# A change to a kernel

A Trainium2 kernel in raw Bass. Each change is traced through the code before it is run; then its result is given, and at the end why.

## The inputs

From the reference program:

~~~python
D_MODEL = 1024
BATCH = 1
SEQ = 1024
DEPTH = 2
DEC_BATCH = 8
DEC_SEQ = 16
PAST_LEN = 256
CHUNK = 64
QBLOCK = 128
RMS_EPS = 1e-6
NEG_BIG = -1e30
RWKV_HEADS = 8
RWKV_HEAD_DIM = 64
RWKV_WIDTH = RWKV_HEADS * RWKV_HEAD_DIM
DECAY_LORA = 64
AAA_LORA = 64
RWKV_SHIFT_WIDTH = 3 * RWKV_WIDTH + DECAY_LORA + AAA_LORA
GN_EPS = 64e-5
MLA_HEADS = 8
MLA_NOPE = 64
MLA_ROPE = 32
MLA_V = 64
MLA_Q_LORA = 384
MLA_KV_LORA = 256
MLA_WIDTH = MLA_HEADS * MLA_V
ROPE_THETA = 10000.0
SB_HEADS = 8
SB_HEAD_DIM = 64
SB_WIDTH = SB_HEADS * SB_HEAD_DIM
N_BRANCH = 3
IN_SIZES = (RWKV_SHIFT_WIDTH, RWKV_WIDTH, MLA_Q_LORA, MLA_KV_LORA, MLA_ROPE, MLA_WIDTH,
            SB_WIDTH, SB_WIDTH, SB_WIDTH, SB_WIDTH, N_BRANCH * D_MODEL)
D_IN = (RWKV_SHIFT_WIDTH + RWKV_WIDTH + MLA_Q_LORA + MLA_KV_LORA + MLA_ROPE + MLA_WIDTH
        + 4 * SB_WIDTH + N_BRANCH * D_MODEL)
RWKV_SIZES = (RWKV_WIDTH, RWKV_WIDTH, RWKV_WIDTH, DECAY_LORA, AAA_LORA)
~~~

The reference program's inputs, by name, type and shape:

~~~text
x_prompt: float32 [1, 1024, 1024]
x_sample: float32 [8, 16, 1024]
state_rwkv_wkv: float32 [2, 8, 8, 64, 64]
state_rwkv_shift: float32 [2, 8, 1, 1664]
cache_mla_ckv: float32 [2, 8, 256, 256]
cache_mla_krope: float32 [2, 8, 256, 32]
cache_sb_k: float32 [2, 8, 256, 8, 64]
cache_sb_v: float32 [2, 8, 256, 8, 64]
c_prompt: float32 [1, 1024]
c_sample: float32 [8, 1024]
w_ada: float32 [2, 1024, 3072]
b_ada: float32 [2, 3072]
norm_g: float32 [2, 1024]
w_in: float32 [2, 1024, 8480]
rwkv_mu: float32 [2, 1664]
rwkv_w0: float32 [2, 512]
rwkv_w_up: float32 [2, 64, 512]
rwkv_a0: float32 [2, 512]
rwkv_a_up: float32 [2, 64, 512]
rwkv_k_k: float32 [2, 512]
rwkv_k_a: float32 [2, 512]
rwkv_r_k: float32 [2, 512]
rwkv_gn_g: float32 [2, 512]
rwkv_gn_b: float32 [2, 512]
w_br_rwkv: float32 [2, 512, 1024]
mla_q_norm: float32 [2, 384]
mla_w_uq: float32 [2, 384, 768]
mla_kv_norm: float32 [2, 256]
mla_w_ukv: float32 [2, 256, 1024]
mla_qn_nope: float32 [2, 64]
mla_qn_rope: float32 [2, 32]
mla_kn_nope: float32 [2, 64]
mla_kn_rope: float32 [2, 32]
w_br_mla: float32 [2, 512, 1024]
w_br_sb: float32 [2, 512, 1024]
w_out: float32 [2, 1024, 1024]
~~~

## The kernel

This version passes the check below. Parts that the changes do not touch are left out, as marked.

~~~python
from contextlib import ExitStack, contextmanager
from dataclasses import dataclass
import numpy as np
import concourse.bass as bass
from concourse import mybir
ALU = mybir.AluOpType
ACT = mybir.ActivationFunctionType
AX = mybir.AxisListType
F32 = mybir.dt.float32
P = 128
D = 1024
KD = D // P
# ... lines 13 to 15 left out
TS = 16
PAST = 256
T = TP + NB * TS
NT = T // P
NPT = TP // P
TG = 384
NTG = T // TG
# ... lines 23 to 26 left out
QK = 96
# ... lines 28 to 30 left out
PADW = 1 + TP + NB * (TS + 1)
# ... lines 32 to 47 left out
def shape_constants():
# ... lines 49 to 59 left out
    in_chunk, at = row % 64, np.arange(64)[None]
# ... lines 61 to 82 left out
        self.eng, self.own, self.n = eng, own, {}
# ... lines 84 to 116 left out
def build(nc, A, O, only=None):
    with ExitStack() as ctx:
        def sbt(name, shape, dt=F32):
            return ctx.enter_context(nc.sbuf_tensor(name, shape, dt))
        S = Stages(nc)
        y_tail = nc.alloc_semaphore("y_tail_stored")
        ps = ctx.enter_context(nc.psum_tensor("banks", [P, 8, 512], F32))
# ... lines 124 to 136 left out
        with S.stage("consts_loaded", "c_loaded", "tanh_done", "silu_done", "cT_ready", "vec") as (block, sb, (consts_loaded, c_loaded, tanh_done, silu_done, cT_ready, vec)):
# ... lines 138 to 144 left out
            def _(act):
                act.wait_ge(c_loaded, 16)
                nc.scalar.activation(th[:, :], c[:, :], ACT.Tanh, scale=0.5).then_inc(tanh_done, 1)
# ... lines 148 to 163 left out
        for l in range(LAYERS):
            x_in = x_rows(A["x_prompt"], A["x_sample"]) if l == 0 else x_rows(O["y_prompt"], O["y_sample"])
            with ExitStack() as early:
                def keep(name, shape):
                    return early.enter_context(nc.sbuf_tensor(f"{name}_{S.k}", shape, F32))
                E = EarlyTiles(par=[keep(f"parameters{i}", [P, 14]) for i in range(2)], kT=keep("k_shifted", [P, T]), w=[keep(f"w_piece{i}", [P, KD, P]) for i in range(2)],
# ... lines 170 to 188 left out
def modulation(nc, S, A, l, ps, con, gates, x_state, hT, cT, E):
    ident = con("ident")
    V, ACTE, mm = nc.vector, nc.scalar, nc.tensor.matmul
# ... lines 192 to 195 left out
    with S.stage(*names) as (block, sb, (b_loaded, bg_loaded, gates_stored, w0_loaded, w1_loaded, w2_loaded, w3_loaded, x0_loaded, x1_loaded, x2_loaded, lora_loaded, shift_loaded, first_loaded,
# ... lines 197 to 201 left out
        w_lora, pad, d, mu = sb("w_lora_in", [P, KD, P]), sb("lora_padded", [P, PADW]), sb("lora_difference", [P, T]), sb("lora_mu", [P, 1])
# ... lines 203 to 208 left out
        ss = sb("sum_squares", [P, NT])
        xn = [sb(f"xn{i}", [P, D]) for i in range(2)]
        @block.sync
        def _(sp):
# ... lines 213 to 226 left out
            sp.dma_start(mu[:, :], A["mu_lora"][l]).then_inc(shift_loaded, 16)
            sp.dma_start(seqs(pad[:, 1 + TP:PADW])[:, :, 0], A["shift0"][l, 12], allow_slow_non_contiguous=True).then_inc(shift_loaded, 16)
# ... lines 229 to 232 left out
            count = load_first(sp, A, l, con, E, None, 0, first_loaded)
            sp.wait_ge(rows_copied, 4)
            sp.dma_start(gates, gate[:, :, :]).then_inc(gates_stored, 16)
            sp.wait_ge(first_loaded, count)
# ... lines 237 to 286 left out
        def _(act):
            own = InOrder(act, act_own)
            for q in range(3):
# ... lines 290 to 292 left out
                ACTE.activation(ss[:, 3 * q:3 * q + 3], ss[:, 3 * q:3 * q + 3], ACT.Sqrt, scale=1.0 / D, bias=con("eps")[:, 0:1]).then_inc(roots_done, 1)
                act.wait_ge(rstd_done, q + 1)
                for i in range(3 * q, 3 * q + 3):
                    if i >= 2:
                        act.wait_ge(x_turned, i - 1)
                    ACTE.activation(xn[i % 2][:, :], X[:, i, :], ACT.Copy, scale=ss[:, i:i + 1]).then_inc(xn_done, 1)
            act.wait_ge(modT_copied, 1)
            act.wait_ge(turned_copied, NT)
            for k in range(KD // 2, KD):
                ACTE.activation(hT[:, k, 0:TP], hT[:, k, 0:TP], ACT.Identity, scale=scaleT[:, k, 0:1], bias=shiftT[:, k, 0:1]).then_inc(act_scaled, 1)
            def evacuate(n):
                act.wait_ge(projected, n + 1)
                for a, part_s, b in pad_parts(n):
                    src = ps[:, 2 + n, a]
# ... lines 307 to 311 left out
            def row(j):
                act.wait_ge(rows_ready, j + 1)
                ACTE.activation(gate[:, j // 2, 512 * (j % 2):512 * (j % 2) + 512], ps[:, (5, 6, 7, 2)[j], :], ACT.Copy).then_inc(rows_copied, 1)
# ... lines 315 to 320 left out
            for n, c in ((1, slice(0, 2 * TG)), (2, slice(2 * TG, T))):
                act.wait_ge(shifted, n)
                ACTE.activation(E.lora[0:64, c], E.lora[0:64, c], ACT.Tanh)
        @block.vector
        def _(dve):
# ... lines 326 to 332 left out
            for q in range(3):
                dve.wait_ge(roots_done, q + 1)
                V.reciprocal(ss[:, 3 * q:3 * q + 3], ss[:, 3 * q:3 * q + 3]).then_inc(rstd_done, 1)
# ... lines 336 to 374 left out
def seqs(ap):
    return ap.rearrange("p (b t) -> p b t", t=TS + 1)
# ... lines 377 to 416 left out
def load_first(sp, A, l, con, R, h, nx, sem, tails=0, store_tail=None):
    n = 0
    if nx is not None:
        for dst, src in ((R.wl[:, :], A["w_lora"][l, nx]), (R.w[0][:, :, :], A["w_cols"][l, G_K + nx]), (R.w[1][:, :, :], A["w_cols"][l, G_R + nx])):
            sp.dma_start(dst, src).then_inc(sem, 16)
# ... lines 422 to 426 left out
        for dst, src in ((R.kT[:, :], con("reset")), (R.par[nx % 2][:, 0:10], A["rw_par"][l, nx])):
            sp.dma_start(dst, src).then_inc(sem, 16)
# ... lines 429 to 453 left out
def rwkv_solve(nc, S, A, l, ps, con, yg, T_, h, nx, tails):
    ident = con("ident")
    V, mm = nc.vector, nc.tensor.matmul
    RW, BK, vT, WS = T_.RW[h % 2], T_.BK, T_.vT, T_.WS
    TM, SI, SS, Z = T_.TM, T_.SI, T_.SS, T_.Z
    names = ("rows_ready", "rows_copied", "scores_ready", "sc_masked", "masked", "akv_ready", "akv_copied", "power_ready", "power_copied",
             "e_ready", "e_added", "xg_ready", "xg_copied", "q_ready", "q_added", "w_rows", "w_ready", "w_copied", "scores_read", "first_loaded", "tail_rooted", "tail_normed", "tail_turned", "tail_gated", "vec", "act_own")
    with S.stage(*names) as (block, sb, (rows_ready, rows_copied, scores_ready, sc_masked, masked, akv_ready, akv_copied, power_ready, power_copied,
                                         e_ready, e_added, xg_ready, xg_copied, q_ready, q_added, w_rows, w_ready, w_copied, scores_read, first_loaded, tail_rooted, tail_normed, tail_turned, tail_gated, vec, act_own)):
        KA = [sb(f"scores_ka{s}", [P, 2, 64]) for s in range(2)]
        PW = [[sb(f"power1_{s}", [P, 2, P]) for s in range(2)], [sb("power2", [P, 2, P])] * 2, [sb("power4", [P, 2, P])] * 2]
# ... lines 465 to 473 left out
        tail, before = h >= 1, h - 1
# ... lines 475 to 626 left out
        def _(act):
            copy = nc.scalar.activation
            def rows(i):
# ... lines 630 to 635 left out
                copy(TM[:, i, 0:3, :].rearrange("p q n -> p (q n)"), ps[:, 3, P:4 * P], ACT.Copy).then_inc(rows_copied, 1)
            def power(i, n):
# ... lines 638 to 640 left out
                dst, w = (PW[n + 1][0], 2 * P) if n < 2 else (P8, P)
# ... lines 642 to 659 left out
            def w(i):
# ... lines 661 to 663 left out
                if i == NPT:
                    copy(WS[:, :], ps[:, 2, 0:P], ACT.Copy).then_inc(w_copied, 1)
                else:
                    copy(RW[:, i, 2:6:3, :], ps[:, 2, 0:P].rearrange("p (s n) -> p s n", s=2), ACT.Copy).then_inc(w_copied, 1)
            if tail:
                sg, own = T_.st[:, 2 * first_row:2 * end_row], InOrder(act, act_own)
                own(copy(sg, sg, ACT.Ln, scale=1.0 / 64, bias=con("eps")[:, 1:2]))
                copy(sg, sg, ACT.Exp, scale=-0.5).then_inc(tail_rooted, 1)
# ... lines 672 to 682 left out
        def _(dve):
# ... lines 684 to 686 left out
            def mask(i, k):
# ... lines 688 to 695 left out
                elif k == 1:
                    for r, rc in enumerate(HALVES):
                        src = ps[rc, 0:2, 0:2 * P].rearrange("p h (q s n) -> p h q s n", q=2, s=2)[:, :, :, 1, :]
                        if i == NPT:
                            dst = SS[rc, :, :].rearrange("p h (q n) -> p h q n", q=2)[:, :, :, 64 * r:64 * r + 64]
                        else:
                            dst = SI[rc, i, :, :].rearrange("p h (q n) -> p h q n", q=2)
                            if r == 0:
                                dst = dst[:, :, ::-1, :]
                        tri = con("tri16" if i == NPT else "tri64")[rc].unsqueeze(1).unsqueeze(1).broadcast_to([64, 2, 2, 64])
                        last = V.tensor_tensor(dst, src, tri, ALU.mult)
# ... lines 707 to 766 left out
                solved(i - 1, 6)
                inverse(i, 1)
                mask(i + 1, 2)
                mask(i + 1, 3)
                inverse(i, 2)
                mask(i + 1, 4)
                solved(i - 1, 7)
                mask(i + 1, 1)
# ... lines 775 to 786 stand in the diff
    end = KD * (n + 1) - GATE_LEAD
    return -1 if end <= 0 else min(NCK, -(-end // (GATE_MID + GATE_END)) - 1)
def rwkv_fused(nc, S, A, O, l, ps, con, hT, yg, zg, ahead, R, h, nx):
    ident = con("ident")
    V, ACTE = nc.vector, nc.scalar
# ... lines 792 to 814 stand in the diff
        kT, rT, aT = R.kT, sb("r_shifted", [P, T]), sb("a_gate", [P, T])
        if prep:
            wl, sh = R.wl, R.sh
            raw = [sb(f"raw{j}", [P, T]) for j in range(2)]
            last_rows = sb("last_rows", [P, 3, 1 + NB])
            um = sb("mu_times_raw", [P, PADW])
            par, pend = R.par[nx % 2], R.pend[nx % 2]
            nRW, BK, vT = R.RW[nx % 2], R.BK, R.vT
# ... lines 823 to 825 left out
        if scan:
            RW, TM, SI, SS, Z = R.RW[h % 2], R.TM, R.SI, R.SS, R.Z
# ... lines 828 to 831 left out
            SD = sb("state_decayed", [P, P])
            U = sb("u_rows_sample", [P, P])
            wide = [sb(f"by_sequence{i}", [P, NB, 64]) for i in range(4)]
            y0 = sb("y_from_state", [P, P])
            st = R.st
            sq = wide[0]
            out = kT
        def span(q):
# ... lines 840 to 845 stand in the diff
        @block.sync
        def _(sp):
            if not scan:
                sp.dma_start(O["shift_p"][l, 12], R.ends[:, 0:1]).then_inc(ends_stored, 16)
                sp.dma_start(O["shift_s"][l, 12], R.ends[:, 1:]).then_inc(ends_stored, 16)
            if prep:
                sp.wait_ge(fill_ready, FILL_AT["k", 2] + 1)
                sp.dma_start(w[0][:, :, :], A["w_cols"][l, G_V + nx]).then_inc(w0_loaded, 16)
                sp.wait_ge(fill_ready, FILL_AT["r", 2] + 1)
                sp.dma_start(w[1][:, :, :], A["w_cols"][l, G_ZA + nx]).then_inc(w1_loaded, 16)
                for x, kind in enumerate("krv"):
                    j = mu_of[kind]
                    sp.wait_ge(shifted, x + 1)
                    sp.dma_start(O["shift_p"][l, 4 * j + nx], last_rows[:, j, 0:1]).then_inc(shift_stored, 16)
                    sp.dma_start(O["shift_s"][l, 4 * j + nx], last_rows[:, j, 1:]).then_inc(shift_stored, 16)
            else:
                sp.dma_start(ahead[:, :].rearrange("p (k n) -> p k n", k=2), A["w_lat"][l, :, 0:2]).then_inc(ahead_loaded, 16)
            if scan:
# ... lines 864 to 868 left out
                if not prep:
                    for i in range(2):
                        sp.wait_ge(g_made, NTG * (i + 1))
                        sp.dma_start(zg[i], t[i][:, :]).then_inc(g_stored, 16)
                sp.wait_ge(s_scaled, NCK + 2)
# ... lines 874 to 877 left out
                sp.dma_start(yg[0, h, :, span(2)], out[:, span(2)]).then_inc(R.y_tail if prep else y_stored, 16)
                if not prep:
# ... lines 880 to 882 left out
                sp.wait_ge(y_stored, 32 if prep else 64)
                if not prep:
                    sp.wait_ge(g_stored, 32)
                    sp.wait_ge(ahead_loaded, 16)
            if prep:
                sp.wait_ge(shift_stored, 96)
# ... lines 889 to 891 left out
        def _(pool):
# ... lines 893 to 895 left out
            if scan:
                pool.wait_ge(z_sigmoid, 1)
                G.tensor_tensor(R.zs[h % 2][:, :], R.zs[h % 2][:, :], t[2][:, :], ALU.mult).then_inc(z_gated, 1)
            for n in range(NCK):
                if scan and n + 1 < NCK:
                    pool.wait_ge(s_scaled, n + 3)
                    G.tensor_tensor(SD[:, :], ST[:, :], R.pend[h % 2][:, n + 1:n + 2].broadcast_to([P, P]), ALU.mult).then_inc(sd_made, 1)
                if prep and n == 14:
                    pool.wait_ge(shifted, 3)
                    released(pool, "bs", 1)
                    released(pool, "bs", 2)
                    G.tensor_tensor(R.bonus[nx % 2][:, :], rT[:, :], vT[:, :], ALU.mult)
        @block.tensor
        def _(pe):
            mm = nc.tensor.matmul
            place = [0, 0]
            def fill(count):
# ... lines 913 to 919 stand in the diff
                                pe.wait_ge(free[fill_bank[n]], turn_of[n])
                        elif n >= 2:
                            pe.wait_ge(g_made, n - 1)
                        if kind == "v" and g == 0:
                            pe.wait_ge(w0_loaded, 16)
                        if kind == "z" and g == 0:
                            pe.wait_ge(w1_loaded, 16)
                        if kind == "ss" and g == 0:
                            pe.wait_ge(squared, 1)
                        if kind == "bs" and g == 0:
                            pe.wait_ge(prod_done, 1)
                    if kind == "lw":
                        last = mm(dst, wl[0:64, :], R.lora[0:64, c], start=True, stop=True)
                    elif kind == "la":
                        last = mm(dst, wl[64:P, :], R.lora[64:P, c], start=True, stop=True)
                    elif kind in ("ss", "bs"):
                        last = mm(dst, con("blockones"), t[2][:, c], start=True, stop=True)
                    elif kind == "g":
                        last = mm(dst, w[g // NTG][:, k, :], hT[:, k, c], start=(k == 0), stop=(k == KD - 1))
                    else:
                        last = mm(dst, w[0 if kind in ("k", "v") else 1][:, k, :], hT[:, k, c], start=(k == 0), stop=(k == KD - 1))
                    count -= 1
                    place[1] += 1
                    if place[1] == (FILL_SIZE[n] if prep else KD):
                        last.then_inc(fill_ready, 1)
                        place[0], place[1] = n + 1, 0
            if not scan:
                fill(1000)
                return
            def turns(q, bank, at=0):
                for x, i in enumerate(range(*Y_GROUPS[q])):
                    last = nc.tensor.transpose(ps[:, bank, at + P * x:at + P * x + P], Y[:, i, :], ident)
# ... lines 952 to 958 left out
            fill(lead - 2 * behind)
            pe.wait_ge(u_added, 1)
            if prep:
# ... lines 962 to 969 left out
            fill(behind)
# ... lines 971 to 978 left out
            fill(behind)
            for n in range(NCK):
                i, c = divmod(n, 2)
                if prep and n == 3:
# ... lines 983 to 985 left out
                if i >= 2:
                    pe.wait_ge(y_copied, i - 1)
                mm(ps[:, ub, 0:P], rows_of(RW, i, 4 - 2 * c), ST[:, :], start=True, stop=True).then_inc(u_ready, 1)
                fill(mid)
                pe.wait_ge(u_added, n + 3)
                mm(ps[:, 6, 0:P], TM[:, i, c, :], TM[:, i, 2 + c, :], start=True, stop=True).then_inc(s_ready, 1)
                for hh in range(2):
# ... lines 993 to 1001 stand in the diff
                    pe.wait_ge(y_normed, 3)
                    pe.wait_ge(y_gated, 2)
                    turns(2, 7)
            fill(1000)
            if not prep:
                pe.wait_ge(y_normed, 4)
                turns(3, 4)
        @block.scalar
        def _(act):
# ... lines 1011 to 1017 stand in the diff
                if kind == "g":
                    ACTE.activation(t[g // NTG][:, c], src, ACT.Sigmoid).then_inc(g_sigmoid, 1)
                    return
                if kind == "lw":
                    ACTE.activation(t[0][:, c], src, ACT.Sigmoid, bias=par[:, W0C:W0C + 1]).then_inc(free[fill_bank[n]], 1)
                elif kind == "la":
                    ACTE.activation(aT[:, c], src, ACT.Sigmoid, bias=par[:, A0:A0 + 1]).then_inc(free[fill_bank[n]], 1)
                elif kind == "z":
                    ACTE.activation(R.zs[nx % 2][:, c], src, ACT.Copy).then_inc(free[fill_bank[n]], 1)
                elif kind == "bs":
                    if g == 0:
                        act.wait_ge(r_done, 1)
                    ACTE.activation(rT[:, c], src, ACT.Copy).then_inc(free[fill_bank[n]], 1)
                else:
                    j = mu_of[kind]
                    mu = par[:, MU + j:MU + j + 1]
                    if g == 0:
                        if kind != "k":
                            act.wait_ge(shifted, 1 if kind == "r" else 2)
# ... lines 1037 to 1045 stand in the diff
                ACTE.activation(t[2][:, :], R.zs[h % 2][:, :], ACT.Sigmoid).then_inc(z_sigmoid, 1)
            for n in range(-1, NCK + 1):
                for q in range(len(fills)):
                    if chunk_of(q) == n:
                        evacuate(q)
                if n == 1:
                    ACTE.preload_act_table_set("natural_log_exp_and_others")
                if prep:
                    if n == 1:
                        act.wait_ge(summed, 1)
                        act.wait_ge(par_done, 1)
                        for half in range(2):
                            ACTE.activation(half_of(nRW, 0, half), tile_half(t[0], half), ACT.Exp, scale=-E_HALF)
                        ACTE.activation(rows_of(nRW, NPT, 0), t[0][:, TP:T], ACT.Exp, scale=-E_HALF)
                        for half in range(2):
                            ACTE.activation(half_of(nRW, 3, half), tile_half(t[1], half), ACT.Exp, scale=-E_HALF)
                        ACTE.activation(rows_of(nRW, NPT, 3), t[1][:, TP:T], ACT.Exp, scale=-E_HALF)
                        ACTE.activation(pend[:, 0:NCK], t[1][:, 63:TP:64], ACT.Exp, scale=-E_HALF)
                        ACTE.activation(pend[:, NCK:], t[1][:, TP + TS - 1:T:TS], ACT.Exp, scale=-E_HALF)
                        own(ACTE.activation(eb[:, :], t[1][:, :], ACT.Exp, scale=E_HALF))
                        ACTE.activation(t[1][:, :], aT[:, :], ACT.Identity, scale=par[:, KA:KA + 1], bias=par[:, OKA:OKA + 1]).then_inc(exps_done, 1)
                    if n == 2:
                        act.wait_ge(shifted, 1)
                        if scan:
                            act.wait_ge(z_gated, 1)
                        ACTE.activation(t[2][:, :], kT[:, :], ACT.Square, scale=par[:, KK:KK + 1]).then_inc(squared, 1)
                    if n == 7:
                        act.wait_ge(maxed, 1)
                        own(ACTE.activation(t[0][:, :], t[0][:, :], ACT.Ln))
                        ACTE.activation(t[0][:, :], t[0][:, :], ACT.Exp, scale=-0.5).then_inc(rooted, 1)
                if scan and n % 2 == 1 and 0 <= n < NCK:
# ... lines 1077 to 1079 left out
                    ACTE.activation(Y[0:64, i, :], ps[0:64, ub, 0:P], ACT.Copy)
                    ACTE.activation(Y[64:P, i, :], ps[64:P, ub + 1, 0:P], ACT.Copy).then_inc(y_copied, 1)
                if scan and n in ((4, 8, 13) if prep else (4, 8, 13, 16)):
# ... lines 1083 to 1085 left out
                    own(ACTE.activation(sg, sg, ACT.Ln, scale=1.0 / 64, bias=con("eps")[:, 1:2]))
                    ACTE.activation(sg, sg, ACT.Exp, scale=-0.5).then_inc(stat_out, 1)
        @block.vector
        def _(dve):
            own = InOrder(dve, vec)
            def shift(kind, dst):
# ... lines 1092 to 1095 left out
                V.tensor_copy(last_rows[:, j, 1:], raw_of[kind][:, TP + TS - 1:T:TS])
                V.scalar_tensor_tensor(dst[:, 0:TP], raw_of[kind][:, 0:TP], omu, um[:, 0:TP], ALU.mult, ALU.add)
                own(V.scalar_tensor_tensor(dst[:, TP:T].rearrange("p (b t) -> p b t", t=TS), raw_of[kind][:, TP:T].rearrange("p (b t) -> p b t", t=TS),
                                           omu, seqs(um[:, 1 + TP:PADW])[:, :, 0:TS], ALU.mult, ALU.add), shifted)
            def group(q):
                first, end = Y_GROUPS[q]
                Yg = Y[:, first:end, :].rearrange("p i (h n) -> p (i h) n", n=64)
                return Yg, st[:, 2 * first:2 * end], 2 * (end - first)
# ... lines 1104 to 1114 left out
            def gate(q, bank, at=0):
                c = span(q)
                dve.wait_ge(y_turned, q + 1)
                own(V.scalar_tensor_tensor(out[:, c], ps[:, bank, at:at + c.stop - c.start], R.par[h % 2][:, GG:GG + 1], R.bonus[h % 2][:, c], ALU.mult, ALU.add))
                own(V.scalar_tensor_tensor(out[:, c], out[:, c], R.par[h % 2][:, GB:GB + 1], R.zs[h % 2][:, c], ALU.add, ALU.mult), y_gated)
            if prep:
                own(V.memset(um[:, 0:1], 0.0))
                V.tensor_scalar(par[:, OMU:OMU + 3], par[:, MU:MU + 3], -1.0, 1.0, ALU.mult, ALU.add)
                own(V.tensor_scalar(par[:, OKA:OKA + 1], par[:, KA:KA + 1], -1.0, 1.0, ALU.mult, ALU.add), par_done)
            if scan:
# ... lines 1125 to 1129 left out
                for hh in range(2):
                    hc = slice(64 * hh, 64 * hh + 64)
                    for bank, dst in ((4 + hh, U[:, hc]), (6 + hh, y0[:, hc])):
                        own(V.tensor_tensor(wide[0][:, :, :], ps[:, bank, :].rearrange("p (b n) -> p b n", n=64), seq, ALU.mult))
                        own(V.tensor_reduce(dst, wide[0][:, :, :].rearrange("p b n -> p n b"), AX.X, ALU.add))
# ... lines 1135 to 1143 left out
                own(V.tensor_tensor(SN[:, :].rearrange("p (b n) -> p b n", n=64), ps[:, 4, :].rearrange("p (b n) -> p b n", n=64),
                                    R.pend[h % 2][:, NCK:].unsqueeze(2).broadcast_to([P, NB, 64]), ALU.mult), s_scaled)
            def latent_gates(n):
                for q in range(len(fills)):
                    if not prep and chunk_of(q) == n:
                        dve.wait_ge(g_sigmoid, q + 1)
                        c = cols(q % NTG)
                        V.tensor_tensor(t[q // NTG][:, c], t[q // NTG][:, c], ps[:, q % 2, 0:TG], ALU.mult).then_inc(g_made, 1)
            for n in range(NCK + 1):
                if n == 0:
                    latent_gates(-1)
                if scan and n < NCK:
# ... lines 1156 to 1167 left out
                if prep:
                    if n == 0:
                        released(dve, "lw", 1)
                        released(dve, "lw", 2)
                        own(V.tensor_tensor_scan(t[1][:, :], kT[:, :], t[0][:, :], 0.0, ALU.mult, ALU.add))
                        own(V.tensor_tensor(t[0][:, :], t[1][:, :], t[0][:, :], ALU.subtract), summed)
                    if n == 2:
                        shift("k", kT)
                    if n == 3:
                        dve.wait_ge(exps_done, 1)
                        own(V.tensor_tensor(t[1][:, :], kT[:, :], t[1][:, :], ALU.mult))
# ... lines 1179 to 1185 stand in the diff
                    if n == 7:
                        own(V.scalar_tensor_tensor(t[2][:, :], rT[:, :], par[:, RK:RK + 1], t[1][:, :], ALU.mult, ALU.mult), prod_done)
                    if n == 8:
                        dve.wait_ge(rooted, 1)
                        own(V.scalar_tensor_tensor(t[0][:, :], kT[:, :], par[:, KK:KK + 1], t[0][:, :], ALU.mult, ALU.mult))
                    if n == 9:
                        for half in range(2):
                            V.tensor_tensor(half_of(nRW, 3, half), tile_half(rT, half), half_of(nRW, 3, half), ALU.mult)
                        own(V.tensor_tensor(rows_of(nRW, NPT, 3), rT[:, TP:T], rows_of(nRW, NPT, 3), ALU.mult), r_done)
# ... lines 1195 to 1212 left out
                if scan and n == NCK:
                    gate(2, 7)
                if scan and n in ((5, 10, 14) if prep else (5, 10, 14, 16)):
# ... lines 1216 to 1220 left out
            if scan and not prep:
                gate(3, 4)
def latent_attention(nc, S, A, O, l, ps, con, hT, yg, zg, ahead):
    ident = con("ident")
    V, mm = nc.vector, nc.tensor.matmul
    NL = QL + KVL + RP
    with ExitStack() as ctx:
# ... lines 1228 to 1231 left out
        names = ("wa_loaded", "wb_loaded", "wc_loaded", "ahead_loaded", "loaded", "cached_loaded", "wz0_loaded", "wz1_loaded", "wr_loaded", "z_ready", "z_sigmoid", "z_made",
                 "projected", "copied", "rooted", "normed", "turned", "turned_read", "stored0", "stored1", "kr_stored", "kr_turned", "kr_read", "kr_done",
                 "r_raw", "r_squared", "r_summed", "r_rooted", "r_scaled", "r_turned", "r_made", "vec", "act_own")
        with S.stage(*names) as (block, sb, (wa_loaded, wb_loaded, wc_loaded, ahead_loaded, loaded, cached_loaded, wz0_loaded, wz1_loaded, wr_loaded, z_ready, z_sigmoid, z_made,
                                             projected, copied, rooted, normed, turned, turned_read, stored0, stored1, kr_stored, kr_turned, kr_read, kr_done,
# ... lines 1237 to 1243 left out
            ss = sb("latent_sums", [P, 2, 3])
# ... lines 1245 to 1250 left out
            sq = [sb(f"rope_squares{i}", [P, TG]) for i in range(2)]
            rs = [sb(f"rope_rstd{i}", [P, TG]) for i in range(2)]
            qr2 = sb("query_rope_turned", [P, TG])
            parts = ((0, QL), (QL, QL + KVL), (QL + KVL, NL))
            wz_loaded = (wz0_loaded, wz1_loaded)
            rope = [(j, c) for j in range(NTG) for c in range(2)]
            NR = len(rope)
            def cols(j):
                return slice(TG * j, TG * j + TG)
# ... lines 1260 to 1285 left out
            def _(pe):
                def gate(n):
                    h, j = divmod(n, NTG)
# ... lines 1289 to 1330 left out
                def rope_turn(x):
                    j, c = rope[x]
                    pe.wait_ge(r_scaled, x + 1)
                    mm(ps[:, (x + 2) % 3, 0:TG], con("rot"), qr[c][:, cols(j)], start=True, stop=True).then_inc(r_turned, 1)
# ... lines 1335 to 1341 left out
                for x in range(NR):
# ... lines 1343 to 1349 left out
                    mm(ps[:, 3 + x % 3, 0:TG], con("block32"), sq[x % 2][:, :], start=True, stop=True).then_inc(r_summed, 1)
# ... lines 1351 to 1353 left out
            def _(act):
                own = InOrder(act, act_own)
                def gate(n):
                    h, j = divmod(n, NTG)
                    act.wait_ge(z_ready, n + 1)
                    nc.scalar.activation(zs[h][:, cols(j)], ps[:, 6 + n % 2, 0:TG], ACT.Sigmoid).then_inc(z_sigmoid, 1)
                def norms(i):
# ... lines 1361 to 1368 left out
                    nc.scalar.activation(ss[:, i % 2, :], ss[:, i % 2, :], ACT.Sqrt, bias=con("eps")[:, 0:1]).then_inc(rooted, 1)
# ... lines 1370 to 1378 left out
                def rope_square(x):
# ... lines 1380 to 1382 left out
                    nc.scalar.activation(sq[x % 2][:, :], ps[:, (x + 2) % 3, 0:TG], ACT.Square, scale=RP ** -0.5).then_inc(r_squared, 1)
                rope_square(0)
                for x in range(NR):
# ... lines 1386 to 1390 left out
                    nc.scalar.activation(rs[x % 2][:, :], ps[:, 3 + x % 3, 0:TG], ACT.Sqrt, bias=con("eps")[:, 0:1]).then_inc(r_rooted, 1)
                    gate(x)
            @block.vector
            def _(dve):
                own = InOrder(dve, vec)
                def gate(n):
                    h, j = divmod(n, NTG)
                    dve.wait_ge(z_sigmoid, n + 1)
                    V.tensor_tensor(zs[h][:, cols(j)], zs[h][:, cols(j)], ps[:, 6 + n % 2, 0:TG], ALU.mult).then_inc(z_made, 1)
                dve.wait_ge(loaded, 32)
                for i in range(NT):
                    dve.wait_ge(rooted, i + 1)
# ... lines 1403 to 1434 left out
def latent_pairs(nc, S, A, O, l, ps, con, latT, cqT, qr, zs, yg, zg, ahead):
    ident = con("ident")
    V, mm, Copy = nc.vector, nc.tensor.matmul, ACT.Copy
    scale = float(QK) ** -0.5
# ... lines 1439 to 1456 left out
    bank, norms = [], []
# ... lines 1458 to 1487 left out
    with S.stage(*names) as (block, sb, (once_loaded, par_loaded, ahead_loaded, w0_loaded, w1_loaded, qa_loaded, qb_loaded, gate0_loaded, gate1_loaded,
# ... lines 1489 to 1491 left out
        free = {0: free0, 1: free1, 2: free2, 3: free3, 6: free6, 7: free7}
# ... lines 1493 to 1497 left out
        E = [sb(f"exponentials{i}", [P, TP]) for i in range(3)]
# ... lines 1499 to 1511 left out
        def released(eng, n):
            eng.wait_ge(free[bank[n]], uses[n] + 1)
# ... lines 1514 to 1602 left out
        def _(pe):
            def begin(n):
# ... lines 1605 to 1607 left out
                if uses[n] >= 1:
                    pe.wait_ge(free[bank[n]], uses[n])
# ... lines 1610 to 1623 left out
            def sums(n):
                x = norm_no[n]
                pe.wait_ge(squared, x + 1)
# ... lines 1627 to 1728 left out
        def _(act):
            do = nc.scalar.activation
            def square(n):
# ... lines 1732 to 1735 left out
                do(sq[x % 2][:, :], ps[:, bank[n], 0:2 * P], ACT.Square, scale=0.125).then_inc(squared, 1)
            def root(n):
# ... lines 1738 to 1741 left out
                do(rs[x % 2][:, :], ps[:, bank[n], 2 * P:4 * P], ACT.Ln, bias=con("eps")[:, 0:1]).then_inc(rooted, 1)
                act.wait_ge(rooted, 2 * x + 1)
                do(rs[x % 2][:, :], rs[x % 2][:, :], ACT.Exp, scale=-0.5).then_inc(rooted, 1)
            def value_rows(n):
                kind, h, (first, count), step = fills[n]
                to = VR[:, first:first + count, :].rearrange("p i n -> p (i n)")
                if h == 0:
                    act.wait_ge(fill_ready, nth_fill[n])
                    do(to, ps[:, bank[n], 0:P * count], Copy).then_inc(free[bank[n]], 1)
                else:
                    last_pair = (0, 0, 0, 0, 2, 5, 8)[LA_VALUES.index((first, count))]
                    act.wait_ge(ring_ready, max(ring["v", n], ring["o", NU * (h - 1) + 2 * last_pair + 1]) + 1)
                    do(to, ps[:, ring_bank(("v", n)), 0:P * count], Copy).then_inc(ring_free, 1)
            def exps(u):
# ... lines 1756 to 1760 left out
                do(E[u % 3][:, 0:width(u)], sbank(u)[:, 0:width(u)], ACT.Exp, bias=mx[:, u:u + 1], scale=scale, accum_out=rsum[:, u:u + 1]).then_inc(exps_done, 1)
            def columns(u):
                if u >= U:
                    return
                for g in range(groups(u)):
# ... lines 1766 to 1770 left out
                    do(ET[:, s % 4, units[u][3], 0:cnt, :].rearrange("p q n -> p (q n)"), ps[:, ring_bank(("t", u, g)), 0:P * cnt], Copy).then_inc(ring_free, 1)
            def rows(u):
# ... lines 1773 to 1781 left out
                do(OT[:, row_cols(j)], ps[:, ring_bank(("o", u)), 0:P], Copy).then_inc(ring_free, 1)
# ... lines 1783 to 1806 left out
        def _(dve):
# ... lines 1808 to 1810 left out
            def norm(n):
                kind, h, (what, i), step = fills[n]
                x = norm_no[n]
                dve.wait_ge(rooted, 2 * x + 2)
# ... lines 1815 to 1827 left out
                ins.then_inc(free[bank[n]], 1)
# ... lines 1829 to 1860 left out
def stick_breaking(nc, S, A, O, l, ps, con, hT, yg, ahead, wg0, wgs0):
    ident = con("ident")
    V, Copy, mm = nc.vector, ACT.Copy, nc.tensor.matmul
    NU, NK = len(SB_UNITS), PAST + P
    OUT, FB = 6, 7
# ... lines 1866 to 1868 left out
    at = {x: n for n, x in enumerate(pieces)}
    column = {"q": G_SQ, "k": G_SK, "v": G_SV, "z": G_ZC}
    bank = [(4, 5, FB)[n % 3] if n < 9 else FB for n in range(NTG * len(pieces))]
# ... lines 1872 to 1874 left out
        own = range(9 + 12 * h, min(21 + 12 * h, len(bank)))
# ... lines 1876 to 1887 left out
    before = [sum(groups(x) for x in range(u)) for u in range(len(units) + 1)]
# ... lines 1889 to 1893 left out
    with S.stage(*names) as (block, sb, (w0_loaded, w1_loaded, w2_loaded, kc_loaded, vc_loaded, fill_ready, free4, free5, free7, zeroed, spread,
                                         gate_made, z_ready, taken, weighed, turned, turned_copied, o_ready, o_copied, gated,
                                         kv_stored0, kv_stored1, y_stored0, y_stored1, wg_loaded, wg_sums, vec)):
        w_loaded, free = (w0_loaded, w1_loaded, w2_loaded), {4: free4, 5: free5, FB: free7}
# ... lines 1898 to 1916 left out
        def released(eng, kind, h, g):
            n = NTG * at[kind, h] + g
            eng.wait_ge(free[bank[n]], uses[n] + 1)
# ... lines 1920 to 1922 left out
        def _(sp):
            def load(kind, h):
# ... lines 1925 to 1927 left out
                if n >= 4:
                    sp.wait_ge(fill_ready, NTG * (n - 2))
# ... lines 1930 to 1990 left out
        def _(pool):
# ... lines 1992 to 2006 left out
            for h in range(HP):
# ... lines 2008 to 2011 left out
                for j in range(NPT + 1):
                    c = tile_cols(h, j)
                    pool.wait_ge(o_copied, (NPT + 1) * h + j + 1)
                    pool.wait_ge(gate_made, NTG * (h + 1))
# ... lines 2016 to 2019 left out
        def _(pe):
            def fill(n):
                kind, h = pieces[n // NTG]
                g, wn = n % NTG, n // NTG
                if wn >= 1:
                    pe.wait_ge(w_loaded[wn % 3], 16 * ((wn + 2) // 3))
                if uses[n] >= 1:
                    pe.wait_ge(free[bank[n]], uses[n])
                if kind == "v":
                    for q in range(3):
                        i = 3 * g + q
                        for k in range(KD):
                            last = mm(ps[:, bank[n], P * q:P * q + P], hT[:, k, P * i:P * i + P], w_of[wn][:, k, :], start=(k == 0), stop=(k == KD - 1))
                else:
                    for k in range(KD):
                        last = mm(ps[:, bank[n], 0:TG], w_of[wn][:, k, :], hT[:, k, TG * g:TG * g + TG], start=(k == 0), stop=(k == KD - 1))
                last.then_inc(fill_ready, 1)
# ... lines 2037 to 2061 left out
            def turns(u):
                pe.wait_ge(weighed, u + 1)
                for g in range(groups(u)):
# ... lines 2065 to 2067 left out
                    else:
                        pe.wait_ge(free[4 + n], 3)
# ... lines 2070 to 2112 left out
        def _(act):
            copy = nc.scalar.activation
            def evacuate(n):
                kind, h = pieces[n // NTG]
                g = n % NTG
                c, src = slice(TG * g, TG * g + TG), ps[:, bank[n], 0:TG]
# ... lines 2119 to 2134 left out
                else:
                    if h >= 1:
                        act.wait_ge(gate_made, NTG * (h - 1) + g + 1)
                    copy(ZS[h % 2][:, c], src, ACT.Sigmoid)
                    ins = copy(zraw[:, c], src, Copy)
                ins.then_inc(free[bank[n]], 1)
# ... lines 2141 to 2149 left out
            def columns(u):
                if not 0 <= u < len(units):
                    return
                for g in range(groups(u)):
# ... lines 2154 to 2158 left out
                    copy(WT[:, slot(u, g) % 4, units[u][3], 0:cnt, :].rearrange("p q n -> p (q n)"), ps[:, 4 + m % 2, 0:P * cnt], Copy).then_inc(turned_copied, 1)
            def rows(u):
# ... lines 2161 to 2167 left out
                copy(OT[h % 2][:, c], ps[:, OUT, 0:P], Copy).then_inc(o_copied, 1)
# ... lines 2169 to 2199 left out
def quarter_sums(eng, own, w, s, half, sem=None):
# ... lines 2201 to 2205 left out
def merge(nc, S, A, l, ps, con, hT, yg, gates, x_in, x_out, wg0, wgs0):
    V, mm = nc.vector, nc.tensor.matmul
# ... lines 2208 to 2210 left out
    with S.stage(*names) as (block, sb, (y0_loaded, y1_loaded, wg0_loaded, wg1_loaded, wb0_loaded, wb1_loaded, gate_sums, branch_sums, y_sums, h_sums,
# ... lines 2212 to 2239 left out
        def cols(tp, q):
            return slice(THALF * tp + TQ * q, THALF * tp + TQ * q + TQ)
# ... lines 2242 to 2400 left out
        def _(act):
            do = nc.scalar.activation
            def keep(u, j, dst, bank):
                act.wait_ge(products, 14 * u + j)
                do(dst, ps[:, bank, 0:TQ], ACT.Copy).then_inc(kept, 1)
            def tanh(u, q):
                act.wait_ge(added, 6 * u + q + 1)
                do(gq[:, q, :], gq[:, q, :], ACT.Tanh, scale=0.5).then_inc(tanh_done, 1)
            for u in range(NU):
# ... lines 2410 to 2418 left out
                do(gq[:, 3, :], ps[:, 0, 0:TQ], ACT.Tanh, scale=0.5).then_inc(tanh_done, 1)
# ... lines 2420 to 2424 left out
            def out_keep(x, n, j, read):
# ... lines 2426 to 2428 left out
                do(ok[:, j, :], ps[:, 3 * (x % 2) + (0, 0, 2)[j], :], ACT.Copy).then_inc(out_kept, 1)
# ... lines 2430 to 2435 left out
        def _(dve):
# ... lines 2437 to 2448 left out
            for u, (tp, b, m) in enumerate(units):
                def quarter(q, row, col, src, sem=None):
                    out = M[:, 2 * m + row, cols(tp, col)]
                    if b == 0:
                        own(V.scalar_tensor_tensor(out, gq[:, q, :], 1.0, src, ALU.add, ALU.mult), sem)
                    else:
                        own(V.scalar_tensor_tensor(gq[:, q, :], gq[:, q, :], 1.0, src, ALU.add, ALU.mult), sem)
# ... lines 2456 to 2499 left out
def lay_out(i):
    cat = np.concatenate
    col = {}
    at = 0
# ... lines 2504 to 2572 left out
~~~

## The check

Each version is built for the chip and then run in the instruction-level simulator with its race detector on. The run must end, and the outputs must be finite and agree with the reference within bounds. A version can fail by a data race, a semaphore race, a deadlock, NaN or inf, wrong values, a read of memory that it has not written, or a refusal by the build. The simulator fills memory that was never written with NaN and refuses most reads of bytes that still belong to an earlier tile. The race detector takes semaphore waits and drains, with what follows from them, as order. Queue order serves between TensorE's matmuls and transposes, except in the row-tile case below; on another engine it does not order a compute instruction's write after an earlier compute instruction's read, whatever the distance. It also counts as data races, when nothing orders them, two engines on one PSUM bank and 32-partition quadrant, reads included; two matmuls from different row tiles of one tiling mode into one bank and quadrant; and two Pool instructions in which different Q7 cores both read or both write the same 16 partitions, the cores being counted from each operand's start partition. A wait on an engine's compute instruction covers its earlier compute instructions. Most reads of SBUF or PSUM bytes last written under another tensor's name are refused, padding included.

## Change 1, to the kernel above

~~~diff
--- before.py
+++ after.py
@@ -775,12 +775,17 @@
 FILL = [(kind, g) for g in range(NTG) for kind in ("lw", "la")] + [(kind, g) for kind in ("k", "r", "ss", "v", "bs", "z") for g in range(NTG)]
 FILL_AT = {u: n for n, u in enumerate(FILL)}
 FILL_SIZE = [KD if kind in "zkrv" else 1 for kind, g in FILL]
-FILL_LEAD, FILL_MID, FILL_END = 24, 1, 4
+FILL_LEAD, FILL_MID = 24, 1
+FILL_ENDS = (6, 3, 4, 4, 3, 3, 5, 6, 3, 5, 4, 4, 4, 3, 4, 4)
 NCK = TP // 64
 Y_GROUPS = ((NPT, NT), (0, 3), (3, 6), (6, NPT))
 def fill_chunk(n):
     end = sum(FILL_SIZE[:n + 1]) - FILL_LEAD
-    return -1 if end <= 0 else min(NCK, -(-end // (FILL_MID + FILL_END)) - 1)
+    chunk = -1
+    while end > 0 and chunk < NCK:
+        chunk += 1
+        end -= FILL_MID + FILL_ENDS[chunk] if chunk < NCK else end
+    return chunk
 GATE_FILL = [("g", n) for n in range(2 * NTG)]
 GATE_LEAD, GATE_MID, GATE_END = 18, 1, 1
 def gate_chunk(n):
@@ -792,23 +797,23 @@
     MU, W0C, A0, KK, KA, RK, GG, GB, OMU, OKA = 0, 3, 4, 5, 6, 7, 8, 9, 10, 13
     scan, prep = h is not None, nx is not None
     names = ("w0_loaded", "w1_loaded", "par_done", "fill_ready", "free0", "free1", "summed", "exps_done",
-             "z_sigmoid", "shifted", "squared", "maxed", "rooted", "prod_done", "r_done", "shift_stored", "free2", "free3", "free4", "free5",
+             "z_sigmoid", "shifted", "squared", "maxed", "rooted", "prod_done", "r_done", "shift_stored", "free2", "free3", "free4", "free5", "free7",
              "state_out", "u_ready", "u_added", "y_ready", "y_copied", "s_ready", "s_scaled",
              "stat_in", "stat_out", "y_normed", "y_turned", "y_gated", "y_stored", "z_gated", "sd_made", "g_sigmoid", "g_made", "g_stored", "ahead_loaded", "ends_stored", "vec", "act_own")
     with S.stage(*names) as (block, sb, (w0_loaded, w1_loaded, par_done, fill_ready, free0, free1, summed, exps_done,
-                                         z_sigmoid, shifted, squared, maxed, rooted, prod_done, r_done, shift_stored, free2, free3, free4, free5,
+                                         z_sigmoid, shifted, squared, maxed, rooted, prod_done, r_done, shift_stored, free2, free3, free4, free5, free7,
                                          state_out, u_ready, u_added, y_ready, y_copied, s_ready, s_scaled,
                                          stat_in, stat_out, y_normed, y_turned, y_gated, y_stored, z_gated, sd_made, g_sigmoid, g_made, g_stored, ahead_loaded, ends_stored, vec, act_own)):
-        free = (free0, free1, free2, free3, free4, free5)
+        free = {0: free0, 1: free1, 2: free2, 3: free3, 4: free4, 5: free5, 7: free7}
         fills, chunk_of = (FILL, fill_chunk) if prep else (GATE_FILL, gate_chunk)
         if not prep:
             fill_bank = [x % 2 for x in range(len(GATE_FILL))]
         elif scan:
-            fill_bank = [0, 1, 2, 3, 0, 1, 3] + [x % 2 for x in range(len(FILL) - 7)]
+            fill_bank = [0, 1, 2, 3, 0, 1, 3] + [(0, 1, 7)[x % 3] if 7 + x < FILL_AT["v", 0] else x % 2 for x in range(len(FILL) - 7)]
         else:
-            fill_bank = [x % len(free) for x in range(len(FILL))]
+            fill_bank = [x % 6 for x in range(len(FILL))]
         turn_of = [fill_bank[:x].count(b) for x, b in enumerate(fill_bank)]
-        lead, mid, end = (FILL_LEAD, FILL_MID, FILL_END) if prep else (GATE_LEAD, GATE_MID, GATE_END)
+        lead, mid, ends = (FILL_LEAD, FILL_MID, FILL_ENDS) if prep else (GATE_LEAD, GATE_MID, (GATE_END,) * NCK)
         behind = 5 if prep else 2
         w = R.w
         t = [sb(f"temp{j}", [P, T]) for j in range(3)]
@@ -840,6 +845,8 @@
             return slice(P * Y_GROUPS[q][0], P * Y_GROUPS[q][1])
         def cols(g):
             return slice(TG * g, TG * g + TG)
+        def fill_dst(n):
+            return ps[:, fill_bank[n], 0:TG]
         def released(eng, kind, g):
             n = FILL_AT[kind, g]
             eng.wait_ge(free[fill_bank[n]], turn_of[n] + 1)
@@ -913,7 +920,7 @@
                 while count > 0 and place[0] < len(fills):
                     n, k = place
                     kind, g = fills[n]
-                    c, dst = cols(g % NTG), ps[:, fill_bank[n], 0:TG]
+                    c, dst = cols(g % NTG), fill_dst(n)
                     if k == 0:
                         if prep:
                             if turn_of[n] >= 1:
@@ -993,9 +1000,11 @@
                     hc = slice(64 * hh, 64 * hh + 64)
                     last = mm(ps[:, ub, hc], SI[:, i, hh, :], TM[:, i, 2 + c, hc], start=False, stop=True, skip_group_check=True)
                 last.then_inc(y_ready, 1)
-                fill(end)
+                fill(ends[n])
                 if n == 10:
                     pe.wait_ge(y_normed, 2)
+                    if prep:
+                        pe.wait_ge(free[7], fill_bank.count(7))
                     turns(0, 7, 384)
                     turns(1, 7)
                 if n == 14:
@@ -1011,7 +1020,7 @@
             own = InOrder(act, act_own)
             def evacuate(n):
                 kind, g = fills[n]
-                c, src = cols(g % NTG), ps[:, fill_bank[n], 0:TG]
+                c, src = cols(g % NTG), fill_dst(n)
                 if kind in ("ss",):
                     return
                 act.wait_ge(fill_ready, n + 1)
@@ -1037,9 +1046,9 @@
                         ACTE.activation(seqs(um[:, 1 + TP:PADW])[:, :, 0], sh[:, j, :], ACT.Copy, scale=mu)
                     for a, s, b in pad_parts(g):
                         if s is None:
-                            ACTE.activation(um[:, b], ps[:, fill_bank[n], a], ACT.Copy, scale=mu)
+                            ACTE.activation(um[:, b], src[:, a], ACT.Copy, scale=mu)
                         else:
-                            ACTE.activation(seqs(um[:, b])[:, :, 1:], ps[:, fill_bank[n], a].rearrange("p (b t) -> p b t", t=TS), ACT.Copy, scale=mu)
+                            ACTE.activation(seqs(um[:, b])[:, :, 1:], src[:, a].rearrange("p (b t) -> p b t", t=TS), ACT.Copy, scale=mu)
                     ACTE.activation(raw_of[kind][:, c], src, ACT.Copy).then_inc(free[fill_bank[n]], 1)
             ACTE.preload_act_table_set("sigmoid_and_others")
             if scan:
@@ -1179,7 +1188,7 @@
                     for g in range(NTG):
                         if fill_chunk(FILL_AT["ss", g]) == n:
                             dve.wait_ge(fill_ready, FILL_AT["ss", g] + 1)
-                            own(V.tensor_scalar(t[0][:, cols(g)], ps[:, fill_bank[FILL_AT["ss", g]], 0:TG], 1e-24, None, ALU.max), maxed if g == NTG - 1 else None)
+                            own(V.tensor_scalar(t[0][:, cols(g)], fill_dst(FILL_AT["ss", g]), 1e-24, None, ALU.max), maxed if g == NTG - 1 else None)
                             V.engine_nop().then_inc(free[fill_bank[FILL_AT["ss", g]]], 1)
                     if n == 6:
                         shift("r", rT)
~~~

### Trace

**Step 1. The hunks.**
- Schedule: `FILL_END` 4 becomes `FILL_ENDS` (16 entries), and `fill_chunk` becomes a loop.
- Names: semaphore `free7` is added and `free` becomes a dict. With scan and prep, fills 7 to 14 rotate over banks 0, 1, 7. Prep alone uses `x % 6`, and `ends` is indexed per chunk.
- `fill_dst(n)` names `ps[:, fill_bank[n], 0:TG]` and is used by PE, ACT and DVE.
- PE: `fill(ends[n])`, and at n = 10 with prep a wait on `free[7]` before the turns into bank 7.
- ACT: pad copies read `src[:, a]`.
- DVE: the `ss` maximum reads `fill_dst`.

**Step 2. Sizes and chunks.** T = 1024 + 8·16 = 1152, so NTG = 3, NCK = 16 and there are 24 fills. Indices: lw/la 0-5, k 6-8, r 9-11, ss 12-14, v 15-17, bs 18-20, z 21-23. Matmuls issued by the end of each fill: 1..6; k 14, 22, 30; r 38, 46, 54; ss 55, 56, 57; v 65, 73, 81; bs 82, 83, 84; z 92, 100, 108.
PE capacity (lead 24, then 1 + ends[n]) after chunks 0..15: 31, 35, 40, 45, 49, 53, 59, 66, 70, 76, 81, 86, 91, 95, 100, 105.

**Step 3. Does `fill_chunk` agree with PE?** The conditional binds as `end -= (MID + ENDS) if chunk < NCK else end`, so chunk 16 ends the loop and `FILL_ENDS[16]` is never read. k2: 30 − 24 = 6, less 7, gives chunk 0. r0 2, r1 4, r2 6, ss 6, v0 7, v1 9, v2 10, bs 11, z0 13, z1 14, z2 16. Each agrees with the capacity row. Against the old formula, k2 moved 1→0, r2 5→6, v0 8→7, v2 11→10, z1 15→14.

**Step 4. Banks.** With scan, indices 0-6 use 0,1,2,3,0,1,3. Then k1 0, k2 1, r0 7, r1 0, r2 1, ss0 7, ss1 0, ss2 1, v0 0, v1 1, v2 0, bs0 1, bs1 0, bs2 1, z0 0, z1 1, z2 0. From v0 the expression is `x % 2` with x = 8, which gives 0. Bank 7 holds r0 and ss0, so its count is 2.

**Step 5. Can r0 write bank 7 while its earlier contents are being read?** Its first matmul is number 31, the last of chunk 0's `fill(6)`. `turn_of` is 0, so it has no wait of its own. DVE reads bank 7 before the loop through `(6 + hh, y0[:, hc])`. PE has passed `pe.wait_ge(u_added, n + 3)`, value 3, in chunk 0 before this fill. The first two `u_added` increments belong to the prologue, and the third is DVE's for chunk 0, after those reads. A wait on that instruction covers the earlier reads. Inside the loop the scan's printed uses before the turns are bank 6 for the state and `ub`, `ub + 1` for rows. The assignment of `ub` is left out, and no printed line puts it at 7.

**Step 6. Bank 7 from r0 to the turns.** ACT evacuates r0 at n = 2 and increments `free7` to 1. ss0 has turn 1, so PE waits for `free7` ≥ 1 before writing. DVE waits `fill_ready` 13, reads bank 7, and its `engine_nop` raises `free7` to 2. This second increment cannot precede the first, because ss0's fill stands between them, so neither wait can be met by a different increment. At n = 10 PE waits for 2, then issues `turns(0, 7, 384)` and `turns(1, 7)`. The DVE read is therefore ordered before the transposes. Matmul 56 and later never name bank 7, so no fill meets the turns.

**Step 7. Does r2's move to chunk 6 deadlock with ss2?** r2 ends at matmul 54, the mid fill of chunk 6. Matmuls 55, 56, 57 are in `fill(5)`. ss1 needs r1 released (ACT n = 4). ss2 is in bank 1 and needs r2 released, by ACT at n = 6. ACT's n = 5 row copy needs only chunk 5's output, so ACT reaches r2 and waits `fill_ready` 12, already on its way. DVE at n = 6 serves chunk 6's scan first, whose `s_ready` PE gives before the end fill, then waits 13, 14, 15. Matmul 58 starts v0 in bank 0 and needs ss1's nop, which DVE issues before asking for ss2. There is no circle. DVE's `shift("r")` follows ss. Its release waits are left out, but ACT supplies r2 without waiting on that shift.

**Step 8. v0 at n = 7, ahead of `maxed`.** Could ACT's wait hold up `rooted` in a circle? ACT waits `fill_ready` 16 (matmul 65, chunk 7 ends at 66) and `shifted` 2, from DVE n = 6. DVE at n = 7 waits for nothing that ACT does after this. DVE waits `rooted` at n = 8, after PE chunk 7 can complete. PE chunk 8 asks for `y_copied` 3, given at ACT n = 5. `um` is protected by `shifted` 2. `raw_of` is left out, but the shared copies of k and r have been consumed once `shifted` is 2.

**Step 9. Later fills.** v2 starts at 74 in chunk 9 and waits for v0, released at ACT n = 7. v2 ends at 81, exactly chunk 10's last matmul and before PE's `y_normed` wait, so ACT n = 10 is not starved. bs0 (82) needs v1 (ACT 9), bs1 needs v2 (ACT 10). bs2 needs bs0, evacuated at ACT n = 11 after `r_done` from DVE n = 9. z1 ends at 100, chunk 14's last matmul, ahead of the `y_normed` 3 wait. That norm needs ACT's statistics of n = 13, not z1. z2 starts at 101 in chunk 15 and z0 was released at ACT 13. PE chunk 12 asks `y_copied` 5 (ACT 9) and chunk 14 asks 6 (ACT 11), both reachable.

**Step 10. k2 at n = 0.** ACT now waits `fill_ready` 9 there (matmul 30, in chunk 0). PE's chunk 0 needs DVE n = 0's `u_added`, which DVE gives before its lw waits. Those lw releases are ACT's at n = −1 anyway. `shift("k")` at DVE n = 2 still comes later.

**Step 11. Other users of the moved data.** DVE overwrites `t[2]` at n = 7. It has waited for `fill_ready` 15, so all ss matmuls have read it. Pool's `released(pool, "bs", ...)` computes its values from `fill_bank` and `turn_of`, so they follow the change. w[0] and w[1] loads are still requested after k2 and r2, and v0 and z0 wait on them.

**Step 12. The other modes.** Prep alone keeps six banks. PE issues everything and returns before the new wait. v0 is in bank 3 behind r0, so ACT at 7 is served. Without prep the gates use banks 0 and 1, ends are all 1, and the `free[7]` wait is skipped.

**Step 13. Operands.** `src[:, a]` starts from column 0 of the same bank, so the addresses match the old ones. 384 fp32 fit a bank. One more semaphore is unpacked in the same order in both lists.

**Step 14. Weighing.** No fault found. The riskiest new access is r0's write to bank 7 at the end of chunk 0, closed by `pe.wait_ge(u_added, n + 3)`. The turns at n = 10 are closed by `pe.wait_ge(free[7], fill_bank.count(7))`. What remains is the unprinted lines, with `ub`, `raw_of` and the release waits in `shift`. The forecast is a pass.

Verdict before the run: it passes the check (chance of passing: 85 in 100).

### Result

The version passed the check.

## Why change 1 passed

A near version failed with a data race:

~~~text
PsumBankConflict: PSUM bank conflict (core 0): DVE READ(banks) and the earlier PE WRITE(banks) both use PSUM bank 6, partitions 0-31, and nothing orders them: the earlier instruction is PE instruction #958 and engine DVE is only synchronized with PE instructions through #950.
Prior Instruction I-2236 :  PE Matmult out=[dt.float32@banks_set+3200:[[4096, 128], [1, 384]]] in=[dt.float32@hT_set:[[9216, 128], [1, 384]], dt.float32@w_piece1_1_set:[[1024, 128], [1, 128]]] start_tensor_calc=True stop_tensor_calc=False tile_size=(128, 128) tile_position=(0, 0) 
[cut]
~~~

From that version to this one:

~~~diff
--- before.py
+++ after.py
@@ -798,17 +798,17 @@
     scan, prep = h is not None, nx is not None
     names = ("w0_loaded", "w1_loaded", "par_done", "fill_ready", "free0", "free1", "summed", "exps_done",
-             "z_sigmoid", "shifted", "squared", "maxed", "rooted", "prod_done", "r_done", "shift_stored", "free2", "free3", "free4", "free5", "free6",
+             "z_sigmoid", "shifted", "squared", "maxed", "rooted", "prod_done", "r_done", "shift_stored", "free2", "free3", "free4", "free5", "free7",
              "state_out", "u_ready", "u_added", "y_ready", "y_copied", "s_ready", "s_scaled",
              "stat_in", "stat_out", "y_normed", "y_turned", "y_gated", "y_stored", "z_gated", "sd_made", "g_sigmoid", "g_made", "g_stored", "ahead_loaded", "ends_stored", "vec", "act_own")
     with S.stage(*names) as (block, sb, (w0_loaded, w1_loaded, par_done, fill_ready, free0, free1, summed, exps_done,
-                                         z_sigmoid, shifted, squared, maxed, rooted, prod_done, r_done, shift_stored, free2, free3, free4, free5, free6,
+                                         z_sigmoid, shifted, squared, maxed, rooted, prod_done, r_done, shift_stored, free2, free3, free4, free5, free7,
                                          state_out, u_ready, u_added, y_ready, y_copied, s_ready, s_scaled,
                                          stat_in, stat_out, y_normed, y_turned, y_gated, y_stored, z_gated, sd_made, g_sigmoid, g_made, g_stored, ahead_loaded, ends_stored, vec, act_own)):
-        free = (free0, free1, free2, free3, free4, free5, free6)
+        free = {0: free0, 1: free1, 2: free2, 3: free3, 4: free4, 5: free5, 7: free7}
         fills, chunk_of = (FILL, fill_chunk) if prep else (GATE_FILL, gate_chunk)
         if not prep:
             fill_bank = [x % 2 for x in range(len(GATE_FILL))]
         elif scan:
-            fill_bank = [0, 1, 2, 3, 0, 1, 3] + [(0, 1, 6)[x % 3] for x in range(len(FILL) - 7)]
+            fill_bank = [0, 1, 2, 3, 0, 1, 3] + [(0, 1, 7)[x % 3] if 7 + x < FILL_AT["v", 0] else x % 2 for x in range(len(FILL) - 7)]
         else:
             fill_bank = [x % 6 for x in range(len(FILL))]
@@ -847,6 +847,5 @@
             return slice(TG * g, TG * g + TG)
         def fill_dst(n):
-            at = P if fill_bank[n] == 6 else 0
-            return ps[:, fill_bank[n], at:at + TG]
+            return ps[:, fill_bank[n], 0:TG]
         def released(eng, kind, g):
             n = FILL_AT[kind, g]
@@ -1005,4 +1004,6 @@
                 if n == 10:
                     pe.wait_ge(y_normed, 2)
+                    if prep:
+                        pe.wait_ge(free[7], fill_bank.count(7))
                     turns(0, 7, 384)
                     turns(1, 7)
~~~

The easiest break is a fill bank that the scan also uses. The rule, from the PSUM skill page and the check, is that two engines on one bank and 32-partition quadrant must be ordered, even at disjoint columns. The near version put fills in bank 6 at offset `P`. `mm(ps[:, 6, 0:P], ...)` writes the state product to that bank in every chunk.

Its message shows a PE write at element 3200 (6·512 + 128), with `w_piece1_1` and the first 384 columns. That fits r0's first matmul, the last of chunk 0's `fill(6)`. Counting from the state product: two `SI` matmuls, five k2 fills, then r0, which is 8 instructions. #950 is thus likely the `s_ready` matmul and #958 r0. DVE has waited only for the first when it reads bank 6. The read itself is not named, and its line is left out.

Here r0 and ss0 use bank 7. Its prologue reads by DVE precede the `u_added` increment behind `pe.wait_ge(u_added, n + 3)`. The `free[7]` turns order ss0 after ACT's reads of r0. `pe.wait_ge(free[7], fill_bank.count(7))`, with value 2, orders DVE's ss0 read before `turns(0, 7, 384)`. From v0 on, fills use banks 0 and 1, so none meets the turns. No run removes that wait alone, so its need is not shown.

On a chip. No chip run of this version is shown, and a pass in the simulator leaves that open.

The trace in hindsight. The forecast was right. Steps 5 and 6 decided it: they close bank 7's entry through `u_added` and its exit through `free[7]` at 2. Recounted, the capacity row 31 to 105, the chunk list, the five moved fills and the banks all hold. Step 5's "The first two `u_added` increments belong to the prologue" and its view of `ub`, step 7's scan order on DVE, and step 8's `raw_of` and DVE waits at n = 7 rest on left-out lines. The pass shows that none of them brings a race or a hang under the check. The trace did not single out sharing a bank with the state product, the danger that the near run shows.

To carry over. When fills move to another PSUM bank, list every other engine's access to that whole bank, whatever the columns, and find the wait that orders the first fill after the earlier reads and the next user after the last fill's read.
